# A change to a kernel

A Trainium2 kernel in raw Bass for eight cores. Each change is traced through the code before it is run; then its result is given, and at the end why.

## The inputs

From the reference program:

~~~python
D_MODEL = 1024
BATCH = 1
SEQ = 1024
DEPTH = 1
HEAD_DIM = 64
N_Q_HEADS = 8
N_KV_HEADS = 2
GROUP = N_Q_HEADS // N_KV_HEADS
WINDOW = 128
BLOCK = 128
ATTN_WIDTH = N_Q_HEADS * HEAD_DIM
KV_WIDTH = N_KV_HEADS * HEAD_DIM
CONV_WIDTH_CH = 512
CONV_TAPS = 3
MIX_WIDTH = ATTN_WIDTH + CONV_WIDTH_CH
IN_WIDTH = ATTN_WIDTH + 2 * KV_WIDTH + 3 * CONV_WIDTH_CH
D_FF = 2816
EPS = 1e-6
NEG_INF = -1e30
kernel_name = "hybrid_swa_sink_shortconv_convffn"
_drawn_inputs = setup_inputs
def setup_inputs(seed: int = 0) -> dict:
    key = jax.random.key(seed)
    ks = jax.random.split(key, 16)
    f = jnp.float32
    L = DEPTH
    def gain(k, n):
        return jnp.ones((L, n), f) + 0.05 * jax.random.normal(k, (L, n), f)
    return {
        "x": jax.random.normal(ks[0], (BATCH, SEQ, D_MODEL), f),
        "attn_norm_w": gain(ks[1], D_MODEL),
        "w_in": jax.random.normal(ks[2], (L, D_MODEL, IN_WIDTH), f) * D_MODEL ** -0.5,
        "q_norm_w": gain(ks[3], HEAD_DIM),
        "k_norm_w": gain(ks[4], HEAD_DIM),
        "sinks": 0.5 * jax.random.normal(ks[5], (L, N_Q_HEADS), f),
        "conv_mix_w": jax.random.normal(ks[6], (L, CONV_TAPS, CONV_WIDTH_CH), f) * CONV_TAPS ** -0.5,
        "attn_out_norm_w": gain(ks[7], ATTN_WIDTH),
        "conv_out_norm_w": gain(ks[8], CONV_WIDTH_CH),
        "w_out": jax.random.normal(ks[9], (L, MIX_WIDTH, D_MODEL), f) * MIX_WIDTH ** -0.5,
        "ffn_norm_w": gain(ks[10], D_MODEL),
        "w_up": jax.random.normal(ks[11], (L, D_MODEL, 2 * D_FF), f) * D_MODEL ** -0.5,
        "ffn_conv_w": jax.random.normal(ks[12], (L, CONV_TAPS, 2 * D_FF), f) * CONV_TAPS ** -0.5,
        "w_down": jax.random.normal(ks[13], (L, D_FF, D_MODEL), f) * D_FF ** -0.5,
    }
def setup_inputs(seed=0):
    import zlib
    import numpy as np
    out = dict(_drawn_inputs(seed))
    spreads = {}
    factors = {'sinks': 8.0}
    for name, (base, spread) in spreads.items():
        noise = np.random.default_rng([zlib.crc32(name.encode()), seed]).standard_normal(out[name].shape)
        drawn = base * np.exp(spread * noise) if base else spread * noise
        out[name] = __import__('jax').numpy.asarray(drawn.astype(out[name].dtype))
    for name, factor in factors.items():
        out[name] = (out[name] * factor).astype(out[name].dtype)
    return out
~~~

## The kernel

This version passes the check below.

~~~python
import numpy as np
import concourse.bass as bass
from concourse import mybir
from contextlib import ExitStack
P = 128
CORES = 8
F32 = mybir.dt.float32
F32R = mybir.dt.float32r
ALU = mybir.AluOpType
ACT = mybir.ActivationFunctionType
D = 1024
SEQ = 1024
OWN = SEQ // CORES
HD = 64
NQ = 8
NKV = 2
GROUP = NQ // NKV
WINDOW = 128
CONV = 512
FF = 2816
TAPS = 3
EPS = 1e-6
NEG = -1e30
KT = D // P
NC = CONV // P
NF = FF // P
LOOK = TAPS - 1
FW = OWN + LOOK
CW = OWN + 2 * LOOK
BACK = LOOK + WINDOW - 1
KW = OWN + BACK
F0 = KW - FW
C0 = KW - CW
G_X = 0
G_F = G_X + KT
G_Q = G_F + KT
G_K = G_Q + 1
G_A = G_K + 1
G_C = G_A + GROUP
T_MIX = G_C + NC
T_FF = T_MIX + NC * TAPS
SINK = T_FF + 2 * NF * TAPS
SINK_H = SINK + NQ
NCOEF = SINK_H + NKV
IDENT = 0
MASK = IDENT + P
MASK_H = MASK + 2 * P
NCONST = MASK_H + BACK
TILE_K, TILE_V, TILE_Q, TILE_C = 0, 1, 2, 2 + GROUP
N_IN = TILE_C + 3 * NC
N_OUT = KT
TILE_OUT = N_IN
TILE_UP = TILE_OUT + N_OUT
CHUNK = 2 * KT * P
SLOTS = 8
OUT_PARTS = [slice(0, 512), slice(512, 768), slice(768, D)]
LAG = 2
RING = LAG + 2
def chunk_order():
    order = [("tiles", t) for t in range(0, TILE_UP, 2)]
    for i in range(NF // 2):
        order += [("tiles", TILE_UP + 4 * i), ("tiles", TILE_UP + 4 * i + 2), ("down", 2 * i)]
    return order
ORDER = chunk_order()
CHUNK_OF = {key: n for n, key in enumerate(ORDER)}
def build(nc):
    x_in_d = nc.dram_tensor("x_cols", (P, KT, KW), F32, kind="ExternalInput").ap()
    coef_d = nc.dram_tensor("coef", (P, NCOEF), F32, kind="ExternalInput").ap()
    const_d = nc.dram_tensor("const", (P, NCONST), F32, kind="ExternalInput").ap()
    w_d = nc.dram_tensor("weights", (len(ORDER), P, CHUNK), F32, kind="ExternalInput").ap()
    out_d = nc.dram_tensor("out_rows", (OWN, D), F32, kind="ExternalOutput").ap()
    with ExitStack() as ctx:
        def sem(name):
            return ctx.enter_context(nc.semaphore(name))
        def sbuf(name, shape, dt=F32):
            return ctx.enter_context(nc.sbuf_tensor(name, shape, dt))
        ring = [sbuf(f"ring{i}", [P, CHUNK]) for i in range(SLOTS)]
        coef = sbuf("coef_sb", [P, NCOEF])
        const = sbuf("const_sb", [P, NCONST])
        ones = sbuf("ones", [P, P])
        head_ones = sbuf("head_ones", [P, P])
        eps = sbuf("eps", [P, 1])
        q_gain = sbuf("q_gain", [P, 1])
        xT = sbuf("xT", [P, KT, KW])
        xg = sbuf("xg", [P, KT, KW])
        xsq = sbuf("xsq", [P, KT, KW])
        x_sum = sbuf("x_sum", [P, KW])
        ln_x = sbuf("ln_x", [P, KW])
        r_x = sbuf("r_x", [P, KW])
        r_xx = sbuf("r_xx", [P, KW])
        k_raw = sbuf("k_raw", [P, KW])
        k_sq = sbuf("k_sq", [P, KW])
        vT = sbuf("vT", [P, KW])
        v_tok = sbuf("v_tok", [P, 3, P])
        q_raw = sbuf("q_raw", [P, GROUP, FW])
        q_sq = sbuf("q_sq", [P, GROUP, FW])
        ln_k = sbuf("ln_k", [P, KW])
        r_k = sbuf("r_k", [P, KW])
        ln_q = sbuf("ln_q", [P, GROUP, FW])
        r_q = sbuf("r_q", [P, GROUP, FW])
        kn = sbuf("kn", [P, KW])
        qn = sbuf("qn", [P, GROUP, FW])
        qn_h = sbuf("qn_h", [P, LOOK * GROUP])
        prob = sbuf("prob", [P, NQ, 2 * P])
        probT = sbuf("probT", [P, 4, GROUP * P])
        mx = sbuf("mx", [P, NQ])
        top = sbuf("top", [P, NQ])
        negm = sbuf("negm", [P, NQ])
        sd = sbuf("sd", [P, NQ])
        es = sbuf("es", [P, NQ])
        den = sbuf("den", [P, NQ])
        dsum = sbuf("dsum", [P, NQ])
        rden = sbuf("rden", [P, NQ])
        HR = LOOK * GROUP
        prob_h = sbuf("prob_h", [HR, NKV, BACK])
        probT_h = sbuf("probT_h", [P, 2 * NKV, HR])
        mx_h = sbuf("mx_h", [HR, NKV])
        top_h = sbuf("top_h", [HR, NKV])
        negm_h = sbuf("negm_h", [HR, NKV])
        sd_h = sbuf("sd_h", [HR, NKV])
        es_h = sbuf("es_h", [HR, NKV])
        den_h = sbuf("den_h", [HR, NKV])
        dsum_h = sbuf("dsum_h", [HR, NKV])
        rden_h = sbuf("rden_h", [HR, NKV])
        aT = sbuf("aT", [P, GROUP, FW])
        a_sq = sbuf("a_sq", [P, GROUP, FW])
        a_pair = sbuf("a_pair", [P, 2, FW])
        ln_a = sbuf("ln_a", [P, FW])
        r_a = sbuf("r_a", [P, FW])
        c_sb = sbuf("c_sb", [P, 2, CW])
        cu = sbuf("cu", [P, 2, CW])
        cacc = sbuf("cacc", [P, 2, FW])
        y = sbuf("y", [P, NC, FW])
        y_sq = sbuf("y_sq", [P, NC, FW])
        y_sum = sbuf("y_sum", [P, FW])
        ln_c = sbuf("ln_c", [P, FW])
        r_c = sbuf("r_c", [P, FW])
        mix = sbuf("mix", [P, KT, FW])
        x1 = sbuf("x1", [P, KT, FW])
        x1g = sbuf("x1g", [P, KT, FW])
        x1_sq = sbuf("x1_sq", [P, KT, FW])
        x1_sum = sbuf("x1_sum", [P, FW])
        ln_f = sbuf("ln_f", [P, FW])
        r_f = sbuf("r_f", [P, FW])
        z = sbuf("z", [P, 2, FW])
        acc_g = sbuf("acc_g", [P, 2, OWN])
        acc_u = sbuf("acc_u", [P, 2, OWN])
        silu_g = sbuf("silu_g", [P, 2, OWN])
        gated = sbuf("gated", [P, 2, OWN])
        act_hi = sbuf("act_hi", [P, RING, OWN], F32R)
        act_lo = sbuf("act_lo", [P, RING, OWN], F32R)
        wd_hi = sbuf("wd_hi", [P, RING, D], F32R)
        wd_lo = sbuf("wd_lo", [P, RING, D], F32R)
        out_sb = prob[:, :, :].rearrange("p h s -> p (h s)")[:, 0:D]
        ident = const[:, IDENT:IDENT + P]
        bank = [ctx.enter_context(nc.psum_tensor(f"bank{i}", [P, 512], F32)) for i in range(8)]
        PROJ = bank[0:3]
        SC = bank[3:7]
        MISC = bank[7]
        PV = [SC[0], SC[2]]
        OUT_BANK = [3, 4, 7, 0, 1, 2, 3, 4]
        UP = bank[0:5]
        SUM_F = bank[5]
        DOWN = bank[6:8]
        TURNED_UP = 4
        TURNED = [UP[(2 * NF - 1 - TURNED_UP) % len(UP)], SUM_F]
        slot_in = [sem(f"slot_in{i}") for i in range(SLOTS)]
        k_tile_in = [sem(f"k_tile_in{i}") for i in range(2)]
        x_in = [sem(f"x_in{i}") for i in range(KT // 2)]
        coef_in = sem("coef_in")
        const_in = sem("const_in")
        out_stored = sem("out_stored")
        set_up = sem("set_up")
        ones_set = sem("ones_set")
        q_gain_set = sem("q_gain_set")
        x_gained = sem("x_gained")
        x_squared = sem("x_squared")
        x_added = sem("x_added")
        x_summed = sem("x_summed")
        x_ln = sem("x_ln")
        x_rms = sem("x_rms")
        rxx_out = sem("rxx_out")
        tile_done = sem("tile_done")
        proj_read = sem("proj_read")
        v_turned = sem("v_turned")
        v_out = sem("v_out")
        k_squared = sem("k_squared")
        q_squared = sem("q_squared")
        qk_summed = sem("qk_summed")
        qk_ln = sem("qk_ln")
        qk_rms = sem("qk_rms")
        qk_normed = sem("qk_normed")
        scores_done = sem("scores_done")
        masked = sem("masked")
        shift = sem("shift")
        exps = sem("exps")
        denom = sem("denom")
        divided = sem("divided")
        prob_turned = sem("prob_turned")
        probT_out = sem("probT_out")
        pv_done = [sem(f"pv_done{n}") for n in range(3)]
        attn_out = sem("attn_out")
        attn_squared = sem("attn_squared")
        attn_added = sem("attn_added")
        attn_summed = sem("attn_summed")
        attn_ln = sem("attn_ln")
        attn_rms = sem("attn_rms")
        mix_attn_out = sem("mix_attn_out")
        conv_chain = sem("conv_chain")
        y_squared = sem("y_squared")
        y_added = sem("y_added")
        y_summed = sem("y_summed")
        y_ln = sem("y_ln")
        y_rms = sem("y_rms")
        mix_conv_out = sem("mix_conv_out")
        x1_out = sem("x1_out")
        x1_gained = sem("x1_gained")
        x1_squared = sem("x1_squared")
        x1_added = sem("x1_added")
        x1_summed = sem("x1_summed")
        x1_ln = sem("x1_ln")
        x1_rms = sem("x1_rms")
        z_out = sem("z_out")
        ff_chain = sem("ff_chain")
        silu_out = sem("silu_out")
        gated_out = sem("gated_out")
        act_hi_out = sem("act_hi_out")
        act_lo_out = sem("act_lo_out")
        wd_hi_out = sem("wd_hi_out")
        wd_lo_out = sem("wd_lo_out")
        down_done = sem("down_done")
        out_done = sem("out_done")
        x1_turned = sem("x1_turned")
        residual_out = sem("residual_out")
        out_copied = [sem(f"out_copied{n}") for n in range(len(OUT_PARTS))]
        def col(c):
            return coef[:, c:c + 1]
        def loaded(key):
            n = CHUNK_OF[key]
            return ring[n % SLOTS], slot_in[n % SLOTS], 16 * (n // SLOTS + 1)
        def conv_tile(j, part):
            return TILE_C + 3 * j + part
        block = ctx.enter_context(nc.Block())
        @block.sync
        def _(sp):
            quarter = CHUNK // 4
            for i in range(2):
                for j in range(2):
                    k = 4 * i + 2 * j
                    sp.dma_start(xT[:, k:k + 2, :], x_in_d[:, k:k + 2, :]).then_inc(x_in[2 * i + j], 16)
                part = slice(i * quarter, (i + 1) * quarter)
                sp.dma_start(ring[0][:, part], w_d[0][:, part]).then_inc(k_tile_in[i], 16)
            sp.dma_start(ring[0][:, 2 * quarter:CHUNK], w_d[0][:, 2 * quarter:CHUNK]).then_inc(slot_in[0], 16)
            for n in range(1, len(ORDER)):
                if n == 2:
                    sp.dma_start(const[:, :], const_d).then_inc(const_in, 16)
                if n >= SLOTS:
                    kind, first = ORDER[n - SLOTS]
                    if kind == "tiles":
                        sp.wait_ge(tile_done, first + 2)
                    else:
                        sp.wait_ge(wd_hi_out, first + 2)
                        sp.wait_ge(wd_lo_out, first + 2)
                sp.dma_start(ring[n % SLOTS][:, :], w_d[n]).then_inc(slot_in[n % SLOTS], 16)
            for n in (1, 2):
                sp.wait_ge(out_copied[n], 1)
                sp.dma_start(out_d[:, OUT_PARTS[n]], out_sb[:, OUT_PARTS[n]]).then_inc(out_stored, 16)
            sp.wait_ge(out_stored, 16 * len(OUT_PARTS))
        @block.gpsimd
        def _(pool):
            pool.memset(eps[:, :], EPS)
            pool.memset(head_ones[:, :], 0.0).then_inc(set_up, 1)
            pool.wait_ge(set_up, 1)
            for h in range(2):
                pool.memset(head_ones[HD * h:HD * (h + 1), HD * h:HD * (h + 1)], 1.0).then_inc(set_up, 1)
            def add_attn_squares(g):
                pool.wait_ge(attn_squared, g + 1)
                pool.tensor_tensor(a_pair[:, g, :], a_sq[:, 2 * g, :], a_sq[:, 2 * g + 1, :], ALU.add).then_inc(attn_added, 1)
            for j in range(1, NC):
                if j == NC - 2:
                    for g in range(2):
                        add_attn_squares(g)
                pool.wait_ge(y_squared, j + 1)
                if j >= 2:
                    pool.wait_ge(y_added, j - 1)
                before = y_sq[:, 0, :] if j == 1 else y_sum[:, :]
                pool.tensor_tensor(y_sum[:, :], before, y_sq[:, j, :], ALU.add).then_inc(y_added, 1)
            for m in range(KT):
                pool.wait_ge(x1_out, m + 1)
                pool.tensor_tensor(x1_sq[:, m, :], x1[:, m, :], x1[:, m, :], ALU.mult).then_inc(x1_squared, 1)
                if m == 0:
                    continue
                pool.wait_ge(x1_squared, m + 1)
                if m >= 2:
                    pool.wait_ge(x1_added, m - 1)
                before = x1_sq[:, 0, :] if m == 1 else x1_sum[:, :]
                pool.tensor_tensor(x1_sum[:, :], before, x1_sq[:, m, :], ALU.add).then_inc(x1_added, 1)
        @block.scalar
        def _(act):
            act.dma_start(coef[:, :], coef_d).then_inc(coef_in, 16)
            nc.scalar.preload_act_table_set("natural_log_exp_and_others")
            def rsqrt_ln(dst, total, width, done):
                act.activation(dst, total, ACT.Ln, bias=eps[:, 0:1], scale=1.0 / width).then_inc(done, 1)
            def rsqrt_exp(dst, ln, done):
                act.activation(dst, ln, ACT.Exp, scale=-0.5).then_inc(done, 1)
            for i in range(KT // 2):
                act.wait_ge(x_in[i], 16)
                act.activation(xsq[:, 2 * i:2 * i + 2, :], xT[:, 2 * i:2 * i + 2, :], ACT.Square).then_inc(x_squared, 1)
            act.wait_ge(set_up, 3)
            act.wait_ge(x_summed, 1)
            rsqrt_ln(ln_x[:, :], MISC[:, 0:KW], D, x_ln)
            act.wait_ge(x_ln, 1)
            rsqrt_exp(r_x[:, :], ln_x[:, :], x_rms)
            act.wait_ge(proj_read, TILE_K + 1)
            act.activation(k_sq[:, :], k_raw[:, :], ACT.Square).then_inc(k_squared, 1)
            act.wait_ge(v_turned, 1)
            act.activation(v_tok[:, :, :], MISC[:, 0:3 * P].rearrange("p (s e) -> p s e", e=P),
                           ACT.Copy).then_inc(v_out, 1)
            for j in range(GROUP):
                act.wait_ge(proj_read, TILE_Q + j + 1)
                act.activation(q_sq[:, j, :], q_raw[:, j, :], ACT.Square).then_inc(q_squared, 1)
            act.wait_ge(qk_summed, 1)
            rsqrt_ln(ln_k[:, :], SC[0][:, 0:KW], HD, qk_ln)
            for j in range(GROUP):
                act.wait_ge(qk_summed, j + 2)
                src = SC[j + 1] if j < 3 else MISC
                rsqrt_ln(ln_q[:, j, :], src[:, 0:FW], HD, qk_ln)
            act.wait_ge(qk_ln, 1)
            rsqrt_exp(r_k[:, :], ln_k[:, :], qk_rms)
            act.wait_ge(qk_ln, 1 + GROUP)
            rsqrt_exp(r_q[:, :, :], ln_q[:, :, :], qk_rms)
            def probT_copy(f):
                act.wait_ge(prob_turned, f + 1)
                act.activation(probT[:, f, :], SC[f][:, :], ACT.Copy).then_inc(probT_out, 1)
            for g in range(NKV):
                act.wait_ge(shift, 3 * g + 3)
                for h in range(GROUP * g, GROUP * (g + 1)):
                    act.activation(prob[:, h, :], prob[:, h, :], ACT.Exp, bias=negm[:, h:h + 1],
                                   accum_out=den[:, h:h + 1])
                cols = slice(GROUP * g, GROUP * (g + 1))
                act.activation(es[:, cols], sd[:, cols], ACT.Exp).then_inc(exps, 1)
            act.wait_ge(shift, 9)
            for g in range(NKV):
                act.activation(prob_h[:, g, :], prob_h[:, g, :], ACT.Exp, bias=negm_h[:, g:g + 1],
                               accum_out=den_h[:, g:g + 1])
            act.activation(es_h[:, :], sd_h[:, :], ACT.Exp).then_inc(exps, 1)
            for j in range(2):
                act.wait_ge(conv_chain, 5 * j + 5)
                act.activation(y_sq[:, j, :], y[:, j, :], ACT.Square).then_inc(y_squared, 1)
            for f in range(4):
                probT_copy(f)
            act.wait_ge(prob_turned, 5)
            act.activation(probT_h[:, :, :], MISC[:, 264:264 + 4 * HR].rearrange("p (s r) -> p s r", r=HR),
                           ACT.Copy).then_inc(probT_out, 1)
            def attn_copy(g):
                act.wait_ge(pv_done[g], 1)
                act.activation(aT[:, 2 * g:2 * g + 2, LOOK:FW], PV[g][:, 0:2 * P].rearrange("p (j t) -> p j t", t=OWN),
                               ACT.Copy).then_inc(attn_out, 1)
            def attn_square(g):
                act.wait_ge(attn_out, g + 2)
                act.activation(a_sq[:, 2 * g:2 * g + 2, :], aT[:, 2 * g:2 * g + 2, :], ACT.Square).then_inc(attn_squared, 1)
            attn_copy(0)
            act.wait_ge(pv_done[2], 1)
            act.activation(aT[:, :, 0:LOOK], MISC[:, 0:HR].rearrange("p (q j) -> p j q", j=GROUP),
                           ACT.Copy).then_inc(attn_out, 1)
            attn_square(0)
            attn_copy(1)
            attn_square(1)
            act.wait_ge(conv_chain, 5 * 2 + 5)
            act.activation(y_sq[:, 2, :], y[:, 2, :], ACT.Square).then_inc(y_squared, 1)
            act.wait_ge(attn_summed, 1)
            rsqrt_ln(ln_a[:, :], SC[1][:, 0:FW], NQ * HD, attn_ln)
            act.wait_ge(attn_ln, 1)
            rsqrt_exp(r_a[:, :], ln_a[:, :], attn_rms)
            act.wait_ge(conv_chain, 5 * NC)
            act.activation(y_sq[:, NC - 1, :], y[:, NC - 1, :], ACT.Square).then_inc(y_squared, 1)
            act.wait_ge(y_summed, 1)
            rsqrt_ln(ln_c[:, :], SC[3][:, 0:FW], CONV, y_ln)
            act.wait_ge(y_ln, 1)
            rsqrt_exp(r_c[:, :], ln_c[:, :], y_rms)
            for m in range(KT):
                act.wait_ge(x1_out, m + 1)
                act.activation(x1g[:, m, :], x1[:, m, :], ACT.Copy, scale=col(G_F + m)).then_inc(x1_gained, 1)
            act.wait_ge(x1_summed, 1)
            rsqrt_ln(ln_f[:, :], SUM_F[:, 0:FW], D, x1_ln)
            act.wait_ge(x1_ln, 1)
            rsqrt_exp(r_f[:, :], ln_f[:, :], x1_rms)
            def round_down(f):
                src, came, value = loaded(("down", f - f % 2))
                act.wait_ge(came, value)
                if f >= RING:
                    act.wait_ge(down_done, f - RING + 1)
                act.activation(wd_hi[:, f % RING, :], src[:, (f % 2) * D:(f % 2 + 1) * D],
                               ACT.Copy).then_inc(wd_hi_out, 1)
            round_down(0)
            for f in range(NF):
                if f < NF - 1:
                    round_down(f + 1)
                act.wait_ge(ff_chain, 6 * f + 3)
                if f >= 2:
                    act.wait_ge(gated_out, f - 1)
                act.activation(silu_g[:, f % 2, :], acc_g[:, f % 2, :], ACT.Silu).then_inc(silu_out, 1)
                act.wait_ge(gated_out, f + 1)
                act.activation(act_hi[:, f % RING, :], gated[:, f % 2, :], ACT.Copy).then_inc(act_hi_out, 1)
            for n in range(2):
                act.wait_ge(x1_turned, n + 1)
                act.activation(out_sb[:, n * 512:(n + 1) * 512], TURNED[n][:, :], ACT.Copy).then_inc(residual_out, 1)
            act.wait_ge(out_copied[0], 1)
            act.dma_start(out_d[:, OUT_PARTS[0]], out_sb[:, OUT_PARTS[0]]).then_inc(out_stored, 16)
        @block.tensor
        def _(pe):
            def product(out, key, t, rhs, first=0, last=KT, before=None):
                w, came, value = loaded(key)
                in_parts = key == ("tiles", 0) and t == 0
                if not in_parts:
                    pe.wait_ge(came, value)
                for k in range(first, last):
                    if in_parts and k % (KT // 2) == 0:
                        pe.wait_ge(k_tile_in[k // (KT // 2)], 16)
                    if before:
                        before(k)
                    mm = pe.matmul(out, w[:, (t * KT + k) * P:(t * KT + k + 1) * P], rhs(k),
                                   start=k == 0, stop=k == KT - 1)
                return mm
            def project(n, between=None):
                start = F0 if TILE_Q <= n < TILE_C or (n >= TILE_C and (n - TILE_C) % 3 == 2) else \
                    C0 if n >= TILE_C else 0
                if n >= 3:
                    pe.wait_ge(proj_read, n - 2)
                def before(k):
                    if n == 0:
                        pe.wait_ge(x_gained, k + 1)
                    if between:
                        between(k)
                product(PROJ[n % 3][:, 0:KW - start], ("tiles", n - n % 2), n % 2,
                        lambda k: xg[:, k, start:KW], before=before).then_inc(tile_done, 1)
            def turn(g):
                pe.wait_ge(divided, g + 1)
                for s in range(2):
                    for i in range(4):
                        mm = pe.transpose(SC[2 * g + s][:, i * P:(i + 1) * P],
                                          prob[:, 4 * g + i, s * P:(s + 1) * P], ident)
                    mm.then_inc(prob_turned, 1)
            def attend(g):
                pe.wait_ge(probT_out, 2 * g + 2)
                for s in range(2):
                    for kv in range(NKV):
                        rows = slice(HD * kv, HD * (kv + 1))
                        mm = pe.matmul(PV[g][rows, 0:2 * P], v_tok[:, 1 + s, rows],
                                       probT[:, 2 * g + s, 2 * kv * P:2 * (kv + 1) * P], start=s == 0, stop=s == 1)
                mm.then_inc(pv_done[g], 1)
            pe.wait_ge(ones_set, 1)
            for _ in range(24):
                pe.matmul(PROJ[2][:, 0:P], ones[:, :], ones[:, :], start=True, stop=True)
            project(TILE_K)
            def sum_squares(k):
                if k == 1:
                    pe.wait_ge(x_added, KT // 2)
                    pe.matmul(MISC[:, 0:KW], ones[:, :], x_sum[:, :], start=True, stop=True).then_inc(x_summed, 1)
            project(TILE_V, sum_squares)
            project(TILE_Q)
            pe.wait_ge(const_in, 16)
            pe.wait_ge(proj_read, TILE_V + 1)
            for s, first in enumerate((0, 1, 1 + P)):
                mm = pe.transpose(MISC[:, s * P:(s + 1) * P], vT[:, first:first + P], ident)
            mm.then_inc(v_turned, 1)
            for j in range(1, GROUP):
                project(TILE_Q + j)
            project(conv_tile(0, 0))
            pe.wait_ge(set_up, 3)
            pe.wait_ge(k_squared, 1)
            pe.matmul(SC[0][:, 0:KW], head_ones[:, :], k_sq[:, :], start=True, stop=True).then_inc(qk_summed, 1)
            for j in range(GROUP):
                pe.wait_ge(q_squared, j + 1)
                if j == 3:
                    pe.wait_ge(v_out, 1)
                pe.matmul((SC[j + 1] if j < 3 else MISC)[:, 0:FW], head_ones[:, :], q_sq[:, j, :],
                          start=True, stop=True).then_inc(qk_summed, 1)
            project(conv_tile(0, 1))
            project(conv_tile(0, 2))
            pe.wait_ge(qk_normed, 2)
            for g in range(2):
                for i in range(2):
                    for kv in range(NKV):
                        rows = slice(HD * kv, HD * (kv + 1))
                        mm = pe.matmul(SC[2 * g + kv][:, i * 2 * P:(i + 1) * 2 * P], qn[rows, 2 * g + i, LOOK:FW],
                                       kn[rows, 1:KW], start=True, stop=True)
                mm.then_inc(scores_done, 1)
            pe.wait_ge(qk_normed, 3)
            def score_back(kv):
                rows = slice(HD * kv, HD * (kv + 1))
                pe.matmul(MISC[0:HR, kv * BACK:(kv + 1) * BACK], qn_h[rows, :], kn[rows, 0:BACK],
                          start=True, stop=True).then_inc(scores_done, 1)
            def score_other_back(k):
                if k == 2:
                    pe.wait_ge(scores_done, 3)
                    score_back(1)
            score_back(0)
            project(conv_tile(1, 0), score_other_back)
            for part in (1, 2):
                project(conv_tile(1, part))
            project(conv_tile(2, 0))
            turn(0)
            project(conv_tile(2, 1))
            turn(1)
            attend(0)
            pe.wait_ge(divided, 3)
            for kv in range(NKV):
                for q in range(LOOK):
                    at = 264 + (kv * LOOK + q) * HR
                    mm = pe.transpose(MISC[:, at:at + HR], prob_h[:, kv, q:q + P], ident[0:HR, 0:HR])
            mm.then_inc(prob_turned, 1)
            project(conv_tile(2, 2))
            pe.wait_ge(probT_out, 5)
            for kv in range(NKV):
                rows = slice(HD * kv, HD * (kv + 1))
                for q in range(LOOK):
                    mm = pe.matmul(MISC[rows, GROUP * q:GROUP * (q + 1)], v_tok[:, q, rows],
                                   probT_h[:, kv * LOOK + q, GROUP * q:GROUP * (q + 1)], start=True, stop=True)
            mm.then_inc(pv_done[2], 1)
            attend(1)
            project(conv_tile(3, 0))
            for g in range(2):
                pe.wait_ge(attn_added, g + 1)
                mm = pe.matmul(SC[1][:, 0:FW], ones[:, :], a_pair[:, g, :], start=g == 0, stop=g == 1)
            mm.then_inc(attn_summed, 1)
            project(conv_tile(3, 1))
            project(conv_tile(3, 2))
            def mixer(m, first, last):
                return product(bank[OUT_BANK[m]][:, 0:FW], ("tiles", TILE_OUT + m - m % 2), m % 2,
                               lambda k: mix[:, k, :], first, last)
            AHEAD = 6
            for m in range(AHEAD):
                if m == 0:
                    pe.wait_ge(mix_attn_out, GROUP)
                if m == 3:
                    pe.wait_ge(y_added, NC - 1)
                    pe.matmul(SC[3][:, 0:FW], ones[:, :], y_sum[:, :], start=True, stop=True).then_inc(y_summed, 1)
                    pe.wait_ge(proj_read, N_IN)
                mixer(m, 0, GROUP)
            pe.wait_ge(mix_conv_out, NC)
            for m in range(AHEAD):
                mixer(m, GROUP, KT).then_inc(tile_done, 1)
            for m in range(AHEAD, KT):
                pe.wait_ge(x1_out, m - AHEAD + 1)
                mixer(m, 0, KT).then_inc(tile_done, 1)
            def up(n):
                if n >= len(UP):
                    pe.wait_ge(z_out, n - len(UP) + 1)
                def gained(k):
                    if n == 0:
                        pe.wait_ge(x1_gained, k + 1 if k < KT - 1 else KT)
                if n == 0:
                    pe.wait_ge(x1_out, AHEAD)
                product(UP[n % len(UP)][:, 0:FW], ("tiles", TILE_UP + n - n % 2), n % 2, lambda k: x1g[:, k, :],
                        before=gained).then_inc(tile_done, 1)
            def down(f, halves=(0, 1)):
                pe.wait_ge(act_lo_out, f + 1)
                pe.wait_ge(wd_lo_out, f + 1)
                r = f % RING
                for n in halves:
                    cols = slice(n * 512, (n + 1) * 512)
                    for i, (a, w) in enumerate(((act_hi, wd_hi), (act_hi, wd_lo), (act_lo, wd_hi))):
                        mm = pe.matmul(DOWN[n][:, :], a[:, r, :], w[:, r, cols], start=f == 0 and i == 0,
                                       stop=f == NF - 1 and i == 2)
                    if f == NF - 1:
                        mm.then_inc(out_done, 1)
                    elif n == 1:
                        mm.then_inc(down_done, 1)
            def turn_mixed():
                for n in range(2):
                    if n == 0:
                        pe.wait_ge(z_out, 2 * NF - TURNED_UP)
                    for i in range(KT // 2):
                        mm = pe.transpose(TURNED[n][:, i * P:(i + 1) * P], x1[:, KT // 2 * n + i, LOOK:FW], ident)
                    mm.then_inc(x1_turned, 1)
            for f in range(NF):
                up(2 * f)
                if f == 0:
                    pe.wait_ge(x1_added, KT - 1)
                    pe.matmul(SUM_F[:, 0:FW], ones[:, :], x1_sum[:, :], start=True, stop=True).then_inc(x1_summed, 1)
                up(2 * f + 1)
                if f >= LAG:
                    down(f - LAG)
            turn_mixed()
            for n in range(2):
                for f in range(NF - LAG, NF):
                    down(f, (n,))
        @block.vector
        def _(dve):
            dve.memset(ones[:, :], 1.0).then_inc(ones_set, 1)
            dve.wait_ge(coef_in, 16)
            def add_x_squares(i):
                dve.wait_ge(x_squared, i + 1)
                if i >= 2:
                    dve.wait_ge(x_added, i - 1)
                dve.tensor_tensor(xsq[:, 0:2, :], xsq[:, 0:2, :], xsq[:, 2 * i:2 * i + 2, :], ALU.add).then_inc(x_added, 1)
            for i in range(KT // 2):
                dve.wait_ge(x_in[i], 16)
                for k in (2 * i, 2 * i + 1):
                    dve.tensor_scalar(xg[:, k, :], xT[:, k, :], col(G_X + k), None, ALU.mult).then_inc(x_gained, 1)
                if i >= 2:
                    add_x_squares(i - 1)
            add_x_squares(KT // 2 - 1)
            dve.wait_ge(x_added, KT // 2 - 1)
            dve.tensor_tensor(x_sum[:, :], xsq[:, 0, :], xsq[:, 1, :], ALU.add).then_inc(x_added, 1)
            dve.tensor_scalar(q_gain[:, :], col(G_Q), float(HD) ** -0.5, None, ALU.mult).then_inc(q_gain_set, 1)
            dve.wait_ge(x_rms, 1)
            dve.tensor_tensor(r_xx[:, :], r_x[:, :], r_x[:, :], ALU.mult).then_inc(rxx_out, 1)
            def take(n, dst, factor):
                dve.wait_ge(tile_done, n + 1)
                src = PROJ[n % 3][:, 0:factor.free_size()]
                dve.tensor_tensor(dst, src, factor, ALU.mult).then_inc(proj_read, 1)
            def take_c(j):
                if j == 0:
                    dve.wait_ge(rxx_out, 1)
                take(conv_tile(j, 0), c_sb[:, j % 2, :], r_xx[:, C0:KW])
            def take_u(j):
                dve.wait_ge(proj_read, conv_tile(j, 0) + 1)
                take(conv_tile(j, 1), cu[:, j % 2, :], c_sb[:, j % 2, :])
            def convolve(j):
                taps = [col(T_MIX + TAPS * j + i) for i in range(TAPS)]
                acc, src = cacc[:, j % 2, :], cu[:, j % 2, :]
                dve.wait_ge(proj_read, conv_tile(j, 1) + 1)
                dve.tensor_scalar(acc, src[:, 2:2 + FW], taps[2], None, ALU.mult).then_inc(conv_chain, 1)
                for i in (1, 0):
                    dve.wait_ge(conv_chain, 5 * j + 2 - i)
                    dve.scalar_tensor_tensor(acc, src[:, i:i + FW], taps[i], acc, ALU.mult, ALU.add).then_inc(conv_chain, 1)
                dve.wait_ge(conv_chain, 5 * j + 3)
                dve.tensor_tensor(acc, acc, r_x[:, F0:KW], ALU.mult).then_inc(conv_chain, 1)
            def take_b(j):
                n = conv_tile(j, 2)
                dve.wait_ge(tile_done, n + 1)
                dve.wait_ge(conv_chain, 5 * j + 4)
                dve.tensor_tensor(y[:, j, :], PROJ[n % 3][:, 0:FW], cacc[:, j % 2, :], ALU.mult).then_inc(conv_chain, 1)
                dve.wait_ge(conv_chain, 5 * j + 5)
                dve.sem_inc(proj_read, 1)
            def shifts(n, m_, t_, nm_, s_, sink):
                dve.wait_ge(masked, n + 1)
                dve.tensor_tensor(t_, m_, sink, ALU.max).then_inc(shift, 1)
                dve.wait_ge(shift, 3 * n + 1)
                dve.tensor_scalar(nm_, t_, -1.0, None, ALU.mult).then_inc(shift, 1)
                dve.tensor_tensor(s_, sink, t_, ALU.subtract).then_inc(shift, 1)
            def mask_max(g):
                dve.wait_ge(scores_done, g + 1)
                for h in range(GROUP * g, GROUP * (g + 1)):
                    mm = dve.tensor_tensor_reduce(out=prob[:, h, :], in0=SC[h // 2][:, (h % 2) * 2 * P:(h % 2 + 1) * 2 * P],
                                                  in1=const[:, MASK:MASK + 2 * P], scale=1.0, scalar=-3e38,
                                                  op0=ALU.add, op1=ALU.max, accum_out=mx[:, h:h + 1])
                mm.then_inc(masked, 1)
                cols = slice(GROUP * g, GROUP * (g + 1))
                shifts(g, mx[:, cols], top[:, cols], negm[:, cols], sd[:, cols],
                       coef[:, SINK + GROUP * g:SINK + GROUP * (g + 1)])
            def mask_max_h():
                dve.wait_ge(scores_done, 4)
                for g in range(NKV):
                    mm = dve.tensor_tensor_reduce(out=prob_h[:, g, :], in0=MISC[0:HR, g * BACK:(g + 1) * BACK],
                                                  in1=const[0:HR, MASK_H:MASK_H + BACK], scale=1.0, scalar=-3e38,
                                                  op0=ALU.add, op1=ALU.max, accum_out=mx_h[:, g:g + 1])
                mm.then_inc(masked, 1)
                shifts(2, mx_h[:, :], top_h[:, :], negm_h[:, :], sd_h[:, :], coef[0:HR, SINK_H:SINK_H + NKV])
            def reciprocals(n, d_, e_, s_, r_):
                dve.wait_ge(exps, n + 1)
                dve.tensor_tensor(s_, d_, e_, ALU.add).then_inc(denom, 1)
                dve.wait_ge(denom, 2 * n + 1)
                dve.reciprocal(r_, s_).then_inc(denom, 1)
                dve.wait_ge(denom, 2 * n + 2)
            def divide(g):
                cols = slice(GROUP * g, GROUP * (g + 1))
                reciprocals(g, den[:, cols], es[:, cols], dsum[:, cols], rden[:, cols])
                for h in range(GROUP * g, GROUP * (g + 1)):
                    mm = dve.tensor_scalar(prob[:, h, :], prob[:, h, :], rden[:, h:h + 1], None, ALU.mult)
                mm.then_inc(divided, 1)
            def divide_h():
                reciprocals(2, den_h[:, :], es_h[:, :], dsum_h[:, :], rden_h[:, :])
                for g in range(NKV):
                    mm = dve.tensor_scalar(prob_h[:, g, :], prob_h[:, g, :], rden_h[:, g:g + 1], None, ALU.mult)
                mm.then_inc(divided, 1)
            take(TILE_K, k_raw[:, :], r_x[:, :])
            take(TILE_V, vT[:, :], r_x[:, :])
            for j in range(GROUP):
                take(TILE_Q + j, q_raw[:, j, :], r_x[:, F0:KW])
            take_c(0)
            take_u(0)
            dve.wait_ge(qk_rms, 1)
            dve.scalar_tensor_tensor(kn[:, :], k_raw[:, :], col(G_K), r_k[:, :], ALU.mult, ALU.mult).then_inc(qk_normed, 1)
            dve.wait_ge(qk_rms, 2)
            dve.wait_ge(q_gain_set, 1)
            flat = lambda t: t[:, :, :].rearrange("p j t -> p (j t)")
            dve.scalar_tensor_tensor(flat(qn), flat(q_raw), q_gain[:, 0:1], flat(r_q),
                                     ALU.mult, ALU.mult).then_inc(qk_normed, 1)
            dve.scalar_tensor_tensor(qn_h[:, :].rearrange("p (q j) -> p j q", j=GROUP), q_raw[:, :, 0:LOOK], q_gain[:, 0:1],
                                     r_q[:, :, 0:LOOK], ALU.mult, ALU.mult).then_inc(qk_normed, 1)
            convolve(0)
            take_b(0)
            dve.wait_ge(const_in, 16)
            for g in range(NKV):
                mask_max(g)
            mask_max_h()
            take_c(1)
            take_u(1)
            convolve(1)
            divide(0)
            take_b(1)
            divide(1)
            divide_h()
            for j in range(2, NC):
                take_c(j)
                if j == NC - 1:
                    dve.wait_ge(attn_rms, 1)
                    for i in range(GROUP):
                        dve.scalar_tensor_tensor(mix[:, i, :], aT[:, i, :], col(G_A + i), r_a[:, :],
                                                 ALU.mult, ALU.mult).then_inc(mix_attn_out, 1)
                take_u(j)
                convolve(j)
                take_b(j)
            dve.wait_ge(y_rms, 1)
            for i in range(NC):
                dve.scalar_tensor_tensor(mix[:, GROUP + i, :], y[:, i, :], col(G_C + i), r_c[:, :],
                                         ALU.mult, ALU.mult).then_inc(mix_conv_out, 1)
            for m in range(KT):
                dve.wait_ge(tile_done, TILE_OUT + m + 1)
                dve.tensor_tensor(x1[:, m, :], bank[OUT_BANK[m]][:, 0:FW], xT[:, m, F0:KW], ALU.add).then_inc(x1_out, 1)
            def ff_convolve(n):
                f, s = n // 2, n % 2
                zt, acc = z[:, s, :], (acc_g, acc_u)[s][:, f % 2, :]
                taps = [col(T_FF + TAPS * (f + s * NF) + i) for i in range(TAPS)]
                dve.wait_ge(tile_done, TILE_UP + n + 1)
                dve.tensor_tensor(zt, UP[n % len(UP)][:, 0:FW], r_f[:, :], ALU.mult).then_inc(z_out, 1)
                dve.wait_ge(z_out, n + 1)
                dve.tensor_scalar(acc, zt[:, 2:2 + OWN], taps[2], None, ALU.mult).then_inc(ff_chain, 1)
                for i in (1, 0):
                    dve.wait_ge(ff_chain, 3 * n + 2 - i)
                    dve.scalar_tensor_tensor(acc, zt[:, i:i + OWN], taps[i], acc, ALU.mult, ALU.add).then_inc(ff_chain, 1)
            dve.wait_ge(x1_rms, 1)
            def down_rest(f):
                src, _, _ = loaded(("down", f - f % 2))
                dve.wait_ge(wd_hi_out, f + 1)
                dve.tensor_tensor(wd_lo[:, f % RING, :], src[:, (f % 2) * D:(f % 2 + 1) * D],
                                  wd_hi[:, f % RING, :].bitcast(F32), ALU.subtract).then_inc(wd_lo_out, 1)
            down_rest(0)
            for f in range(NF):
                ff_convolve(2 * f)
                ff_convolve(2 * f + 1)
                dve.wait_ge(silu_out, f + 1)
                dve.wait_ge(ff_chain, 6 * f + 6)
                dve.tensor_tensor(gated[:, f % 2, :], silu_g[:, f % 2, :], acc_u[:, f % 2, :], ALU.mult).then_inc(gated_out, 1)
                if f < NF - 1:
                    down_rest(f + 1)
                dve.wait_ge(act_hi_out, f + 1)
                dve.tensor_tensor(act_lo[:, f % RING, :], gated[:, f % 2, :], act_hi[:, f % RING, :].bitcast(F32),
                                  ALU.subtract).then_inc(act_lo_out, 1)
            dve.wait_ge(residual_out, 2)
            for n, part in enumerate(OUT_PARTS):
                half = part.start // 512
                dve.wait_ge(out_done, half + 1)
                dve.tensor_tensor(out_sb[:, part], DOWN[half][:, part.start - 512 * half:part.stop - 512 * half],
                                  out_sb[:, part], ALU.add).then_inc(out_copied[n], 1)
def weight_chunks(w_in, w_out, w_up, w_down):
    attn = NQ * HD
    heads = lambda j: [h * HD + d for h in (j, GROUP + j) for d in range(HD)]
    width = NKV * HD
    cols = [list(range(attn, attn + width)), list(range(attn + width, attn + 2 * width))]
    cols += [heads(j) for j in range(GROUP)]
    base = attn + 2 * width
    for j in range(NC):
        for part in (1, 2, 0):
            first = base + part * CONV + j * P
            cols.append(list(range(first, first + P)))
    tiles = [w_in[:, c] for c in cols]
    rows = [r for j in range(GROUP) for r in heads(j)] + list(range(attn, attn + CONV))
    w_out = w_out[rows]
    tiles += [w_out[:, m * P:(m + 1) * P] for m in range(KT)]
    for f in range(NF):
        tiles += [w_up[:, s * FF + f * P:s * FF + (f + 1) * P] for s in range(2)]
    chunks = np.empty((len(ORDER), P, CHUNK), np.float32)
    for n, (kind, first) in enumerate(ORDER):
        if kind == "tiles":
            pair = np.stack(tiles[first:first + 2])
            chunks[n] = pair.reshape(2, KT, P, P).transpose(2, 0, 1, 3).reshape(P, CHUNK)
        else:
            pair = w_down[first * P:(first + 2) * P]
            chunks[n] = pair.reshape(2, P, D).transpose(1, 0, 2).reshape(P, CHUNK)
    return chunks
def constants(core):
    table = np.zeros((P, NCONST), np.float32)
    table[:, IDENT:IDENT + P] = np.eye(P, dtype=np.float32)
    q, s = np.arange(P)[:, None], np.arange(2 * P)[None, :]
    rel = q + P - s
    seen = (rel >= 0) & (rel < WINDOW) & (core * OWN + s - P >= 0)
    table[:, MASK:MASK + 2 * P] = np.where(seen, 0.0, NEG)
    for r in range(LOOK * GROUP):
        rel = (r // GROUP - LOOK) - (np.arange(BACK) - BACK)
        seen = (rel >= 0) & (rel < WINDOW) & (core * OWN + np.arange(BACK) - BACK >= 0)
        table[r, MASK_H:MASK_H + BACK] = np.where(seen, 0.0, NEG)
    return table
def coefficients(attn_norm_w, ffn_norm_w, q_norm_w, k_norm_w, attn_out_norm_w, conv_out_norm_w,
                 conv_mix_w, ffn_conv_w, sinks):
    table = np.zeros((P, NCOEF), np.float32)
    table[:, G_X:G_X + KT] = attn_norm_w.reshape(KT, P).T
    table[:, G_F:G_F + KT] = ffn_norm_w.reshape(KT, P).T
    table[:, G_Q] = np.tile(q_norm_w, 2)
    table[:, G_K] = np.tile(k_norm_w, 2)
    table[:, G_A:G_A + GROUP] = attn_out_norm_w.reshape(NKV, GROUP, HD).transpose(0, 2, 1).reshape(P, GROUP)
    table[:, G_C:G_C + NC] = conv_out_norm_w.reshape(NC, P).T
    table[:, T_MIX:T_MIX + NC * TAPS] = conv_mix_w.reshape(TAPS, NC, P).transpose(2, 1, 0).reshape(P, NC * TAPS)
    table[:, T_FF:T_FF + 2 * NF * TAPS] = ffn_conv_w.reshape(TAPS, 2 * NF, P).transpose(2, 1, 0).reshape(P, -1)
    order = [GROUP * kv + 2 * g + i for g in range(2) for kv in range(NKV) for i in range(2)]
    table[:, SINK:SINK + NQ] = np.broadcast_to(sinks[order], (P, NQ))
    for r in range(LOOK * GROUP):
        table[r, SINK_H:SINK_H + NKV] = sinks.reshape(NKV, GROUP)[:, r % GROUP]
    return table
def kernel(x, attn_norm_w, w_in, q_norm_w, k_norm_w, sinks, conv_mix_w, attn_out_norm_w,
           conv_out_norm_w, w_out, ffn_norm_w, w_up, ffn_conv_w, w_down):
    import concourse.bacc as bacc
    from concourse.bass_utils import run_bass_kernel_spmd
    take = lambda a: np.asarray(a)[0]
    chunks = weight_chunks(take(w_in), take(w_out), take(w_up), take(w_down))
    coef = coefficients(take(attn_norm_w), take(ffn_norm_w), take(q_norm_w), take(k_norm_w),
                        take(attn_out_norm_w), take(conv_out_norm_w), take(conv_mix_w), take(ffn_conv_w), take(sinks))
    padded = np.concatenate([np.zeros((BACK, D), np.float32), take(x)])
    in_maps = []
    for core in range(CORES):
        rows = padded[core * OWN:core * OWN + KW]
        cols = np.ascontiguousarray(rows.T.reshape(KT, P, KW).transpose(1, 0, 2))
        in_maps.append({"x_cols": cols, "coef": coef, "const": constants(core), "weights": chunks})
    nc = bacc.Bacc("TRN2", target_bir_lowering=False, num_devices=1)
    build(nc)
    r = run_bass_kernel_spmd(nc, in_maps, core_ids=list(range(CORES)))
    return np.concatenate([r.results[core]["out_rows"] for core in range(CORES)])[None]
~~~

## The check

Each version is built for the chip and then run in the instruction-level simulator with its race detector on. The run must end, and the outputs must be finite and agree with the reference within bounds. A version can fail by a data race, a semaphore race, a deadlock, NaN or inf, wrong values, a read of memory that it has not written, or a refusal by the build. The simulator fills memory that was never written with NaN and refuses most reads of bytes that still belong to an earlier tile.

## Change 1, to the kernel above

~~~diff
--- before.py
+++ after.py
@@ -89,11 +89,16 @@
         r_x = sbuf("r_x", [P, KW])
         r_xx = sbuf("r_xx", [P, KW])
         k_raw = sbuf("k_raw", [P, KW])
-        k_sq = sbuf("k_sq", [P, KW])
+        k_sq = sbuf("k_sq", [P, KW + 1])
+        k_sq_hi = sbuf("k_sq_hi", [P, KW + 1], F32R)
+        k_sq_lo = sbuf("k_sq_lo", [P, KW + 1], F32R)
         vT = sbuf("vT", [P, KW])
         v_tok = sbuf("v_tok", [P, 3, P])
         q_raw = sbuf("q_raw", [P, GROUP, FW])
         q_sq = sbuf("q_sq", [P, GROUP, FW])
+        q_sq_hi = sbuf("q_sq_hi", [P, GROUP, FW], F32R)
+        q_sq_lo = sbuf("q_sq_lo", [P, GROUP, FW], F32R)
+        head_ones_r = sbuf("head_ones_r", [P, P], F32R)
         ln_k = sbuf("ln_k", [P, KW])
         r_k = sbuf("r_k", [P, KW])
         ln_q = sbuf("ln_q", [P, GROUP, FW])
@@ -137,8 +142,8 @@
         r_c = sbuf("r_c", [P, FW])
         mix = sbuf("mix", [P, KT, FW])
         x1 = sbuf("x1", [P, KT, FW])
-        x1g = sbuf("x1g", [P, KT, FW])
-        x1_sq = sbuf("x1_sq", [P, KT, FW])
+        x1g = xg[:, :, 0:FW]
+        x1_sq = xsq[:, :, 0:FW]
         x1_sum = sbuf("x1_sum", [P, FW])
         ln_f = sbuf("ln_f", [P, FW])
         r_f = sbuf("r_f", [P, FW])
@@ -186,6 +191,9 @@
         v_out = sem("v_out")
         k_squared = sem("k_squared")
         q_squared = sem("q_squared")
+        qk_sq_hi = sem("qk_sq_hi")
+        qk_sq_lo = sem("qk_sq_lo")
+        head_ones_rounded = sem("head_ones_rounded")
         qk_summed = sem("qk_summed")
         qk_ln = sem("qk_ln")
         qk_rms = sem("qk_rms")
@@ -273,13 +281,19 @@
             pool.wait_ge(set_up, 1)
             for h in range(2):
                 pool.memset(head_ones[HD * h:HD * (h + 1), HD * h:HD * (h + 1)], 1.0).then_inc(set_up, 1)
+            pool.wait_ge(set_up, 3)
+            pool.memset(k_sq[:, KW:KW + 1], 0.0).then_inc(set_up, 1)
             def add_attn_squares(g):
                 pool.wait_ge(attn_squared, g + 1)
                 pool.tensor_tensor(a_pair[:, g, :], a_sq[:, 2 * g, :], a_sq[:, 2 * g + 1, :], ALU.add).then_inc(attn_added, 1)
+            def join_attn_pairs():
+                pool.wait_ge(attn_added, 2)
+                pool.tensor_tensor(a_pair[:, 0, :], a_pair[:, 0, :], a_pair[:, 1, :], ALU.add).then_inc(attn_added, 1)
             for j in range(1, NC):
                 if j == NC - 2:
                     for g in range(2):
                         add_attn_squares(g)
+                    join_attn_pairs()
                 pool.wait_ge(y_squared, j + 1)
                 if j >= 2:
                     pool.wait_ge(y_added, j - 1)
@@ -306,28 +320,33 @@
             for i in range(KT // 2):
                 act.wait_ge(x_in[i], 16)
                 act.activation(xsq[:, 2 * i:2 * i + 2, :], xT[:, 2 * i:2 * i + 2, :], ACT.Square).then_inc(x_squared, 1)
-            act.wait_ge(set_up, 3)
+            act.wait_ge(set_up, 4)
+            act.activation(head_ones_r[:, :], head_ones[:, :], ACT.Copy).then_inc(head_ones_rounded, 1)
             act.wait_ge(x_summed, 1)
             rsqrt_ln(ln_x[:, :], MISC[:, 0:KW], D, x_ln)
             act.wait_ge(x_ln, 1)
             rsqrt_exp(r_x[:, :], ln_x[:, :], x_rms)
             act.wait_ge(proj_read, TILE_K + 1)
-            act.activation(k_sq[:, :], k_raw[:, :], ACT.Square).then_inc(k_squared, 1)
+            act.activation(k_sq[:, 0:KW], k_raw[:, :], ACT.Square).then_inc(k_squared, 1)
+            act.wait_ge(k_squared, 1)
+            act.activation(k_sq_hi[:, :], k_sq[:, :], ACT.Copy).then_inc(qk_sq_hi, 1)
             act.wait_ge(v_turned, 1)
             act.activation(v_tok[:, :, :], MISC[:, 0:3 * P].rearrange("p (s e) -> p s e", e=P),
                            ACT.Copy).then_inc(v_out, 1)
             for j in range(GROUP):
                 act.wait_ge(proj_read, TILE_Q + j + 1)
                 act.activation(q_sq[:, j, :], q_raw[:, j, :], ACT.Square).then_inc(q_squared, 1)
+                if j % 2 == 1:
+                    act.wait_ge(q_squared, j + 1)
+                    act.activation(q_sq_hi[:, j - 1:j + 1, :], q_sq[:, j - 1:j + 1, :], ACT.Copy).then_inc(qk_sq_hi, 1)
             act.wait_ge(qk_summed, 1)
             rsqrt_ln(ln_k[:, :], SC[0][:, 0:KW], HD, qk_ln)
-            for j in range(GROUP):
-                act.wait_ge(qk_summed, j + 2)
-                src = SC[j + 1] if j < 3 else MISC
-                rsqrt_ln(ln_q[:, j, :], src[:, 0:FW], HD, qk_ln)
+            for i in range(2):
+                act.wait_ge(qk_summed, i + 2)
+                rsqrt_ln(ln_q[:, 2 * i:2 * i + 2, :], SC[i + 1][:, 0:2 * FW].rearrange("p (j t) -> p j t", t=FW), HD, qk_ln)
             act.wait_ge(qk_ln, 1)
             rsqrt_exp(r_k[:, :], ln_k[:, :], qk_rms)
-            act.wait_ge(qk_ln, 1 + GROUP)
+            act.wait_ge(qk_ln, 3)
             rsqrt_exp(r_q[:, :, :], ln_q[:, :, :], qk_rms)
             def probT_copy(f):
                 act.wait_ge(prob_turned, f + 1)
@@ -467,16 +486,24 @@
             for j in range(1, GROUP):
                 project(TILE_Q + j)
             project(conv_tile(0, 0))
-            pe.wait_ge(set_up, 3)
-            pe.wait_ge(k_squared, 1)
-            pe.matmul(SC[0][:, 0:KW], head_ones[:, :], k_sq[:, :], start=True, stop=True).then_inc(qk_summed, 1)
-            for j in range(GROUP):
-                pe.wait_ge(q_squared, j + 1)
-                if j == 3:
-                    pe.wait_ge(v_out, 1)
-                pe.matmul((SC[j + 1] if j < 3 else MISC)[:, 0:FW], head_ones[:, :], q_sq[:, j, :],
-                          start=True, stop=True).then_inc(qk_summed, 1)
-            project(conv_tile(0, 1))
+            pe.wait_ge(head_ones_rounded, 1)
+            pe.wait_ge(qk_sq_hi, 1)
+            pe.wait_ge(qk_sq_lo, 1)
+            for i, part in enumerate((k_sq_hi, k_sq_lo)):
+                mm = pe.matmul(SC[0][:, 0:KW + 1], head_ones_r[:, :], part[:, :], start=i == 0, stop=i == 1)
+            mm.then_inc(qk_summed, 1)
+            def sum_q_pair(p):
+                pe.wait_ge(qk_sq_hi, p + 2)
+                pe.wait_ge(qk_sq_lo, p + 2)
+                for i, part in enumerate((q_sq_hi, q_sq_lo)):
+                    mm = pe.matmul(SC[p + 1][:, 0:2 * FW], head_ones_r[:, :],
+                                   part[:, 2 * p:2 * p + 2, :].rearrange("p j t -> p (j t)"), start=i == 0, stop=i == 1)
+                mm.then_inc(qk_summed, 1)
+            def sum_last_pair(k):
+                if k == 2:
+                    sum_q_pair(1)
+            sum_q_pair(0)
+            project(conv_tile(0, 1), sum_last_pair)
             project(conv_tile(0, 2))
             pe.wait_ge(qk_normed, 2)
             for g in range(2):
@@ -520,10 +547,8 @@
             mm.then_inc(pv_done[2], 1)
             attend(1)
             project(conv_tile(3, 0))
-            for g in range(2):
-                pe.wait_ge(attn_added, g + 1)
-                mm = pe.matmul(SC[1][:, 0:FW], ones[:, :], a_pair[:, g, :], start=g == 0, stop=g == 1)
-            mm.then_inc(attn_summed, 1)
+            pe.wait_ge(attn_added, 3)
+            pe.matmul(SC[1][:, 0:FW], ones[:, :], a_pair[:, 0, :], start=True, stop=True).then_inc(attn_summed, 1)
             project(conv_tile(3, 1))
             project(conv_tile(3, 2))
             def mixer(m, first, last):
@@ -676,10 +701,20 @@
                 for g in range(NKV):
                     mm = dve.tensor_scalar(prob_h[:, g, :], prob_h[:, g, :], rden_h[:, g:g + 1], None, ALU.mult)
                 mm.then_inc(divided, 1)
+            def q_rest(p):
+                pair = slice(2 * p, 2 * p + 2)
+                dve.wait_ge(qk_sq_hi, p + 2)
+                dve.tensor_tensor(q_sq_lo[:, pair, :], q_sq[:, pair, :], q_sq_hi[:, pair, :].bitcast(F32),
+                                  ALU.subtract).then_inc(qk_sq_lo, 1)
             take(TILE_K, k_raw[:, :], r_x[:, :])
             take(TILE_V, vT[:, :], r_x[:, :])
+            dve.wait_ge(qk_sq_hi, 1)
+            dve.tensor_tensor(k_sq_lo[:, :], k_sq[:, :], k_sq_hi[:, :].bitcast(F32), ALU.subtract).then_inc(qk_sq_lo, 1)
             for j in range(GROUP):
                 take(TILE_Q + j, q_raw[:, j, :], r_x[:, F0:KW])
+                if j == 2:
+                    q_rest(0)
+            q_rest(1)
             take_c(0)
             take_u(0)
             dve.wait_ge(qk_rms, 1)
~~~

### Trace

1. The diff in order.
 - Buffers: `k_sq` widens from KW=257 to 258. New F32R tiles are `k_sq_hi`, `k_sq_lo`, `q_sq_hi`, `q_sq_lo` and `head_ones_r`.
 - `x1g` and `x1_sq` become views of `xg` and `xsq`, columns 0:130.
 - New semaphores: `qk_sq_hi`, `qk_sq_lo`, `head_ones_rounded`.
 - Pool: `k_sq[:, KW:KW+1]` is zeroed (`set_up` reaches 4), and `join_attn_pairs` is added (`attn_added` reaches 3).
 - ACT: waits `set_up` 4, rounds head_ones, the k squares and the q squares in pairs, and takes the q logarithms in two instructions from SC[1] and SC[2].
 - PE: F32R sums into SC[0], SC[1] and SC[2], the last inside `project(conv_tile(0, 1))`. The `set_up`, `k_squared`, `q_squared` and `v_out` waits go. The attention sum is one matmul after `attn_added` 3.
 - DVE: subtractions for k and two q pairs among the takes.

2. Space. Added per partition: 4 + 2·258·4 + 2·4·130·4 + 512 = 4 + 2064 + 4160 + 512 = 6740 bytes. Removed: 2·8·130·4 = 8320. The total falls.

3. Is column 257 of the k operand written before it is read? Pool zeroes `k_sq[:, 257th]` and raises `set_up` to 4: head_ones 1, the two blocks 2 and 3, then `pool.wait_ge(set_up, 3)`, then 4. ACT waits 4 before everything that follows, including the 258-wide Copy. That Copy also waits `k_squared` 1 for columns 0:257. DVE reads all 258 after `qk_sq_hi` 1, which carries both orders. The Pool and ACT writes touch disjoint bytes. The extra column gives 0 in both parts, and `rsqrt_ln` reads only 0:KW.

4. Are the F32R operands legal and rounded? The ACT copies write `head_ones_r`, `k_sq_hi` and `q_sq_hi` as F32R, and DVE subtraction writes the low parts as F32R. These are the operand kinds `act_hi` and `act_lo` have, each with its own writer here. Output widths are 258 and 260 fp32 columns, 1032 and 1040 bytes, within one 2 KiB bank. Both widths are even. Each pair slice of a `[P, 4, 130]` tile is contiguous, so `p j t -> p (j t)` is a plain row of 260. The DVE subtractions have both SBUF inputs starting at partition 0, so the Trainium skill's page on VectorE and its hang between different quadrants does not apply. The squares are carried as high plus low, so the value lost to rounding is only that of the low part.

5. Counts on the new semaphores. `qk_sq_hi` is raised only by ACT: k → 1, after j=1 → 2, after j=3 → 3. `qk_sq_lo` is raised only by DVE: 1, 2, 3. PE waits 1/1 for k, 2/2 for pair 0 and 3/3 for pair 1. `q_squared` before the rounding is waited at 2 and at 4, covering both squares of a pair. `qk_summed` runs 1, 2, 3, raised by the second matmul of each group. ACT waits 1, then 2 and 3. `qk_ln` ends at 3, and the wait is 3.

6. Can the three engines block each other?
 - DVE takes K and V, then waits `qk_sq_hi` 1. ACT reaches that rounding after `proj_read` 1 and needs nothing later from DVE.
 - ACT next waits `v_turned`. PE needs `proj_read` 2 and the constants, both available, since V was taken before the DVE wait.
 - DVE takes Q0, Q1, Q2 (`proj_read` 3, 4, 5), then waits `qk_sq_hi` 2. ACT needs only `proj_read` 4.
 - PE for tile 5 waits `proj_read` 3, for tile 6 it waits 4. DVE takes Q3 (`proj_read` 6), ACT rounds pair 1, and `q_rest(1)` follows.
 - PE in tile 7 at k=2 waits 3/3. DVE raises that before `take_c(0)` and `take_u(0)`, so nothing depends on tile 7. Tile 7 itself waits `proj_read` 5.
 No cycle forms.

7. Does `sum_q_pair(1)` disturb the open projection? Tile 7 accumulates in PROJ[1], bank 1; the pair writes SC[2], bank 5. The skill's PSUM page confines the clearing of has_written bits to the written bank, so tile 7 keeps its partial sum. Each two-matmul group starts on the high part and stops on the low part in its own bank.

8. The `v_out` wait is gone: can MISC be overwritten while ACT copies v from it? The q sum no longer writes MISC. The next write there is `score_back(0)`, behind `qk_normed` 3. DVE raises that after `qk_rms` 2, and ACT raises that by an instruction after the v copy on its strict FIFO. The same path carries the reads of SC[0:3] before the scores overwrite them. `v_tok` is read only after `probT_out`, later still on ACT. The removed `set_up` 3 wait is unneeded, since PE now reads `head_ones_r` behind `head_ones_rounded`.

9. Does `x1g` overwrite `xg` too early? The last readers are the projections up to tile 17, from columns 0, 125 or 127. ACT writes after `x1_out` m+1. For m=0, DVE first waits `tile_done` 19, raised by a mixer matmul. PE matmuls finish in program order, by the skill's TensorE page, so all 18 projections have read. Those readers are behind the DVE writes of `xg`. `up` reads exactly 0:130 behind `x1_gained`, and the fresh values cover those columns.

10. Does `x1_sq` meet readers of `xsq`? The final one is the DVE sum that raises `x_added` to 4. PE waits for it before `x_summed`, ACT and DVE follow through `x_rms`, and Pool writes only after `x1_out`. The ACT squares are ordered through `x_squared` and the same chain. Closed on both write orders.

11. The attention sum. Pool writes a_pair 0 and 1, waits `attn_added` 2, then adds in place to pair 0 and raises 3. That wait covers writes by other Q7 cores. PE waits 3 and reads pair 0, holding all four groups. Pool's earlier inputs need `attn_squared` 2, raised by ACT before it waits `attn_summed`, so the join adds no cycle. SC[1]'s former contents were copied to `probT` before `attn_copy` on ACT.

12. Forecast: no step leaves a fault open. The riskiest access is the reuse of `xg` as `x1g`; `dve.wait_ge(tile_done, TILE_OUT + m + 1)` ahead of `x1_out` closes it. The dropped `v_out` wait is next, closed by the `qk_rms` to `qk_normed` chain. The version is expected to pass, with residual doubt on the builder's treatment of the new F32R shapes.

Verdict before the run: it passes the check (chance of passing: 88 in 100).

### Result

The version passed the check. It also gave the right result on a Trainium2 chip.

## Why change 1 passed

A near version failed with a data race:

~~~text
RaceCondition: Serialization hazard (Pool instruction with Q7 core 0 writing SBUF partitions 64-79 then Pool instruction with Q7 core 4 writing SBUF partitions 64-79): the earlier instruction is Pool instruction #8 and engine Pool is only synchronized with Pool instructions through #6 when the current instruction issues; two Q7 cores both reading, or both writing, the same 16 SBUF partitions at the same time can corrupt data and hang the Pool engine (seen on trn2 hardware). Make the Pool engine wait for the earlier instruction's completion before it issues the current one.
Earlier instruction:
[cut]
~~~

From that version to this one:

~~~diff
--- before.py
+++ after.py
@@ -282,4 +282,5 @@
             for h in range(2):
                 pool.memset(head_ones[HD * h:HD * (h + 1), HD * h:HD * (h + 1)], 1.0).then_inc(set_up, 1)
+            pool.wait_ge(set_up, 3)
             pool.memset(k_sq[:, KW:KW + 1], 0.0).then_inc(set_up, 1)
             def add_attn_squares(g):
~~~

The change adds a Pool memset after the two that fill `head_ones[HD * h:HD * (h + 1), ...]`. The second of those starts at partition 64, so its Q7 cores are counted from there: core 0 writes partitions 64-79. The new `pool.memset(k_sq[:, KW:KW + 1], 0.0)` starts at partition 0, so core 4 writes partitions 64-79. Different bytes, but two Q7 cores would write the same 16 partitions with nothing ordering them.

The line that keeps it right is `pool.wait_ge(set_up, 3)` placed between them. `set_up` is 1 after `head_ones` is cleared and 3 only when both block memsets have completed, so the new memset over all 128 partitions issues after them.

The near version differs by that line alone. Its message names exactly this pair, core 0 and then core 4 on partitions 64-79, with Pool synchronized only through #6 while the earlier instruction is #8. The rule comes from the message; the GPSIMD page of the Trainium skill adds that consecutive Pool instructions are no barrier between cores.

The other new risks close in the code: `x1g` over `xg` behind `tile_done`, and the MISC reuse behind `qk_rms` and `qk_normed`.

The trace in hindsight. The forecast was right. Step 12 decided it, on the closings of steps 3 to 11. Step 3 quotes the deciding `pool.wait_ge(set_up, 3)` and counts `set_up` correctly to 4, but uses it only for the counts. It then clears the write because "The Pool and ACT writes touch disjoint bytes", which is true, yet it never compares the memset with the Pool memsets before it, where disjoint bytes do not help. Step 12 therefore names `xg` reused as `x1g` as the riskiest access, and the near version's failure lay elsewhere. Step 11 does consider other Q7 cores, for the in-place join. The run settles the doubt about "the builder's treatment of the new F32R shapes": the version built, passed and was right on the chip.

To carry over. When a change adds a Pool instruction next to Pool instructions whose operands start at a different partition, count the Q7 cores from each start and check for a completion wait between them, even where the bytes are disjoint.
